# Rescheduling the tail of the last gate layer: Scalar and Vector engine order of gates, squares, norm roots and output scaling over the late column groups

A Trainium2 kernel in raw Bass, reviewed for correctness before it was run.

## The reference

~~~python
import math
import jax, jax.numpy as jnp
from jax import lax
import numpy as np
D_MODEL = 1024
BATCH = 1
SEQ = 1024
DEPTH = 2
PLE_DIM = 256
N_HEADS_DIFF = 4
DIFF_HEAD_DIM = 128
DIFF_HALF = DIFF_HEAD_DIM // 2
N_HEADS_FOX = 4
FOX_HEAD_DIM = 128
DIFF_W = N_HEADS_DIFF * DIFF_HEAD_DIM
FOX_W = N_HEADS_FOX * FOX_HEAD_DIM
MIX_W_EVEN = DIFF_W + FOX_W
EVEN_IN = 3 * DIFF_W + 3 * FOX_W + N_HEADS_FOX
Q_BLOCK = 128
GLA_HEADS = 4
GLA_DK = (D_MODEL // 2) // GLA_HEADS
GLA_DV = D_MODEL // GLA_HEADS
GLA_LOWRANK = 16
GLA_GATE_NORM = 16.0
GLA_CHUNK = 64
MIX_W_ODD = GLA_HEADS * GLA_DV
ODD_IN = 2 * GLA_HEADS * GLA_DK + 2 * GLA_HEADS * GLA_DV + GLA_LOWRANK
D_FF = 4 * D_MODEL
EPS = 1e-6
N_EVEN = (DEPTH + 1) // 2
N_ODD = DEPTH // 2
kernel_name = "hybrid_diff_fox_gla_trunk"
def rmsnorm(x, g):
    xf = x.astype(jnp.float32)
    y = xf * lax.rsqrt(jnp.mean(xf * xf, axis=-1, keepdims=True) + EPS)
    return (y * g.astype(jnp.float32)).astype(x.dtype)
def split_heads(t, n_heads):
    b, s, _ = t.shape
    return t.reshape(b, s, n_heads, -1).transpose(0, 2, 1, 3)
def merge_heads(t):
    b, h, s, d = t.shape
    return t.transpose(0, 2, 1, 3).reshape(b, s, h * d)
def split_cols(t, sizes):
    idx = [int(v) for v in np.cumsum(sizes)[:-1]]
    return jnp.split(t, idx, axis=-1)
def diff_attention(q, k, v, lam):
    b, h, s, _ = q.shape
    scale = DIFF_HALF ** -0.5
    q1, q2 = q[..., :DIFF_HALF] * scale, q[..., DIFF_HALF:] * scale
    k1, k2 = k[..., :DIFF_HALF], k[..., DIFF_HALF:]
    kpos = jnp.arange(s)
    def block(start):
        qb1 = lax.dynamic_slice_in_dim(q1, start, Q_BLOCK, axis=2)
        qb2 = lax.dynamic_slice_in_dim(q2, start, Q_BLOCK, axis=2)
        qpos = start + jnp.arange(Q_BLOCK)
        mask = kpos[None, :] <= qpos[:, None]
        s1 = jnp.einsum('bhqd,bhkd->bhqk', qb1, k1).astype(jnp.float32)
        s2 = jnp.einsum('bhqd,bhkd->bhqk', qb2, k2).astype(jnp.float32)
        a1 = jax.nn.softmax(jnp.where(mask, s1, -jnp.inf), axis=-1)
        a2 = jax.nn.softmax(jnp.where(mask, s2, -jnp.inf), axis=-1)
        w = (a1 - lam * a2).astype(v.dtype)
        return jnp.einsum('bhqk,bhkd->bhqd', w, v)
    out = lax.map(block, jnp.arange(s // Q_BLOCK) * Q_BLOCK)
    return out.transpose(1, 2, 0, 3, 4).reshape(b, h, s, -1)
def forgetting_attention(q, k, v, log_f):
    b, h, s, d = q.shape
    scale = d ** -0.5
    c = jnp.cumsum(log_f, axis=-1)
    kpos = jnp.arange(s)
    def block(start):
        qb = lax.dynamic_slice_in_dim(q, start, Q_BLOCK, axis=2)
        cb = lax.dynamic_slice_in_dim(c, start, Q_BLOCK, axis=2)
        qpos = start + jnp.arange(Q_BLOCK)
        mask = kpos[None, :] <= qpos[:, None]
        sc = jnp.einsum('bhqd,bhkd->bhqk', qb, k).astype(jnp.float32) * scale
        sc = sc + cb[..., :, None] - c[..., None, :]
        a = jax.nn.softmax(jnp.where(mask, sc, -jnp.inf), axis=-1)
        return jnp.einsum('bhqk,bhkd->bhqd', a.astype(v.dtype), v)
    out = lax.map(block, jnp.arange(s // Q_BLOCK) * Q_BLOCK)
    return out.transpose(1, 2, 0, 3, 4).reshape(b, h, s, d)
def gla_chunked(q, k, v, gk):
    b, h, s, dk = q.shape
    dv = v.shape[-1]
    L = GLA_CHUNK
    n = s // L
    def chunks(t):
        return t.reshape(b, h, n, L, t.shape[-1]).transpose(2, 0, 1, 3, 4)
    causal = jnp.arange(L)[:, None] >= jnp.arange(L)[None, :]
    def step(state, inp):
        qc, kc, vc, gc = inp
        bcum = jnp.cumsum(gc, axis=-2)
        o_inter = jnp.einsum('bhld,bhde->bhle', qc * jnp.exp(bcum), state)
        rel = bcum[:, :, :, None, :] - bcum[:, :, None, :, :]
        decay = jnp.exp(jnp.where(causal[:, :, None], rel, -jnp.inf))
        scores = jnp.einsum('bhid,bhjd,bhijd->bhij', qc, kc, decay)
        o_intra = jnp.einsum('bhij,bhjd->bhid', scores, vc)
        b_last = bcum[:, :, -1:, :]
        state = (jnp.exp(b_last[:, :, 0, :])[..., None] * state
                 + jnp.einsum('bhld,bhle->bhde', kc * jnp.exp(b_last - bcum), vc))
        return state, o_inter + o_intra
    s0 = jnp.zeros((b, h, dk, dv), jnp.float32)
    _, o = lax.scan(step, s0, (chunks(q), chunks(k), chunks(v), chunks(gk)))
    return o.transpose(1, 2, 0, 3, 4).reshape(b, h, s, dv)
def even_mixer(hn, w_in, b_f, lam_q1, lam_k1, lam_q2, lam_k2, g_sub, w_o, layer_idx):
    proj = hn @ w_in
    qa, ka, va, qb, kb, vb, fl = split_cols(
        proj, [DIFF_W, DIFF_W, DIFF_W, FOX_W, FOX_W, FOX_W, N_HEADS_FOX])
    lam_init = 0.8 - 0.6 * math.exp(-0.3 * layer_idx)
    f32 = jnp.float32
    lam = (jnp.exp(jnp.sum(lam_q1.astype(f32) * lam_k1.astype(f32)))
           - jnp.exp(jnp.sum(lam_q2.astype(f32) * lam_k2.astype(f32))) + lam_init)
    oa = diff_attention(split_heads(qa, N_HEADS_DIFF), split_heads(ka, N_HEADS_DIFF),
                        split_heads(va, N_HEADS_DIFF), lam)
    oa = rmsnorm(oa, g_sub) * (1.0 - lam_init)
    log_f = jax.nn.log_sigmoid((fl + b_f).astype(f32)).transpose(0, 2, 1)
    ob = forgetting_attention(split_heads(qb, N_HEADS_FOX), split_heads(kb, N_HEADS_FOX),
                              split_heads(vb, N_HEADS_FOX), log_f)
    o = jnp.concatenate([merge_heads(oa), merge_heads(ob).astype(oa.dtype)], axis=-1)
    return o @ w_o
def odd_mixer(hn, w_in, w_gk, b_gk, g_onorm, w_o):
    proj = hn @ w_in
    q, k, v, g, gl = split_cols(
        proj, [GLA_HEADS * GLA_DK, GLA_HEADS * GLA_DK, GLA_HEADS * GLA_DV,
               GLA_HEADS * GLA_DV, GLA_LOWRANK])
    f32 = jnp.float32
    gk = jax.nn.log_sigmoid((gl @ w_gk + b_gk).astype(f32)) / GLA_GATE_NORM
    o = gla_chunked(split_heads(q.astype(f32), GLA_HEADS) * (GLA_DK ** -0.5),
                    split_heads(k.astype(f32), GLA_HEADS),
                    split_heads(v.astype(f32), GLA_HEADS),
                    split_heads(gk, GLA_HEADS))
    o = rmsnorm(o, g_onorm).astype(hn.dtype)
    o = merge_heads(o) * jax.nn.silu(g)
    return o @ w_o
def mlp_sq_relu(hn, w_up, w_down):
    return jnp.square(jax.nn.relu(hn @ w_up)) @ w_down
def setup_inputs(seed: int = 0) -> dict:
    key = jax.random.key(seed)
    ks = jax.random.split(key, 32)
    def nrm(k, shape, scale):
        return jax.random.normal(k, shape, jnp.float32) * scale
    def gain(k, shape):
        return 1.0 + 0.02 * jax.random.normal(k, shape, jnp.float32)
    return {
        "x": nrm(ks[0], (BATCH, SEQ, D_MODEL), 1.0),
        "p": nrm(ks[1], (DEPTH, BATCH, SEQ, PLE_DIM), 1.0),
        "norm_mix": gain(ks[2], (DEPTH, D_MODEL)),
        "norm_mlp": gain(ks[3], (DEPTH, D_MODEL)),
        "norm_ple": gain(ks[4], (DEPTH, D_MODEL)),
        "norm_final": gain(ks[5], (D_MODEL,)),
        "even_w_in": nrm(ks[6], (N_EVEN, D_MODEL, EVEN_IN), D_MODEL ** -0.5),
        "even_b_f": jax.random.uniform(ks[7], (N_EVEN, N_HEADS_FOX), jnp.float32, 1.0, 4.0),
        "lam_q1": nrm(ks[8], (N_EVEN, DIFF_HALF), 0.1),
        "lam_k1": nrm(ks[9], (N_EVEN, DIFF_HALF), 0.1),
        "lam_q2": nrm(ks[10], (N_EVEN, DIFF_HALF), 0.1),
        "lam_k2": nrm(ks[11], (N_EVEN, DIFF_HALF), 0.1),
        "diff_subln": gain(ks[12], (N_EVEN, DIFF_HEAD_DIM)),
        "even_w_o": nrm(ks[13], (N_EVEN, MIX_W_EVEN, D_MODEL), MIX_W_EVEN ** -0.5),
        "odd_w_in": nrm(ks[14], (N_ODD, D_MODEL, ODD_IN), D_MODEL ** -0.5),
        "odd_w_gk": nrm(ks[15], (N_ODD, GLA_LOWRANK, GLA_HEADS * GLA_DK), GLA_LOWRANK ** -0.5),
        "odd_b_gk": nrm(ks[16], (N_ODD, GLA_HEADS * GLA_DK), 0.1),
        "gla_onorm": gain(ks[17], (N_ODD, GLA_DV)),
        "odd_w_o": nrm(ks[18], (N_ODD, MIX_W_ODD, D_MODEL), MIX_W_ODD ** -0.5),
        "w_up": nrm(ks[19], (DEPTH, D_MODEL, D_FF), D_MODEL ** -0.5),
        "w_down": nrm(ks[20], (DEPTH, D_FF, D_MODEL), D_FF ** -0.5),
        "w_ple_gate": nrm(ks[21], (DEPTH, D_MODEL, D_MODEL), D_MODEL ** -0.5),
        "w_ple_proj": nrm(ks[22], (DEPTH, PLE_DIM, D_MODEL), PLE_DIM ** -0.5),
    }
def reference(x, p, norm_mix, norm_mlp, norm_ple, norm_final,
              even_w_in, even_b_f, lam_q1, lam_k1, lam_q2, lam_k2, diff_subln, even_w_o,
              odd_w_in, odd_w_gk, odd_b_gk, gla_onorm, odd_w_o,
              w_up, w_down, w_ple_gate, w_ple_proj):
    h = x
    for i in range(DEPTH):
        j = i // 2
        hn = rmsnorm(h, norm_mix[i])
        if i % 2 == 0:
            h = h + even_mixer(hn, even_w_in[j], even_b_f[j], lam_q1[j], lam_k1[j],
                               lam_q2[j], lam_k2[j], diff_subln[j], even_w_o[j], i)
        else:
            h = h + odd_mixer(hn, odd_w_in[j], odd_w_gk[j], odd_b_gk[j],
                              gla_onorm[j], odd_w_o[j])
        h = h + mlp_sq_relu(rmsnorm(h, norm_mlp[i]), w_up[i], w_down[i])
        gate = jax.nn.sigmoid(rmsnorm(h, norm_ple[i]) @ w_ple_gate[i])
        h = h + gate * (p[i] @ w_ple_proj[i])
    return rmsnorm(h, norm_final)
_drawn_inputs = setup_inputs
def setup_inputs(seed=0):
    import zlib
    import numpy as np
    out = dict(_drawn_inputs(seed))
    spreads = {}
    factors = {'norm_ple': 49.634,
     'norm_final': 7.282,
     'lam_k1': 8.0,
     'lam_q2': 8.0,
     'diff_subln': 5.114,
     'odd_b_gk': 3.101,
     'gla_onorm': 30.901,
     'norm_mlp': 2.786}
    for name, (base, spread) in spreads.items():
        noise = np.random.default_rng([zlib.crc32(name.encode()), seed]).standard_normal(out[name].shape)
        drawn = base * np.exp(spread * noise) if base else spread * noise
        out[name] = __import__('jax').numpy.asarray(drawn.astype(out[name].dtype))
    for name, factor in factors.items():
        out[name] = (out[name] * factor).astype(out[name].dtype)
    return out
~~~

## The kernel before

This version passed the check below.

Parts that the change does not touch are left out, as marked.

~~~python
from contextlib import ExitStack
import concourse.bass as bass
from concourse import mybir
from concourse.alu_op_type import AluOpType as ALU
F32 = mybir.dt.float32
F32R = mybir.dt.float32r
I32 = mybir.dt.int32
ACT = mybir.ActivationFunctionType
AX = mybir.AxisListType.X
ds = bass.ds
P = 128
D = 1024
SEQ = 1024
KT = D // P
HALF = SEQ // 2
NQT = SEQ // P
FF = 4 * D
CHUNKS = FF // HALF
UPS = HALF // P
FOLDED = CHUNKS - 1
PAIRS = KT // 2
BLOCKS = 7
HEADS = 8
DIFF_HEADS = 4
GLA_HEADS = 4
DK = 128
DV = 256
LOWRANK = 16
LEVELS = 7
EPS = 1e-6
SIG_MIX1 = 2 * KT
SIG_GATE1 = SIG_MIX1 + 4 * GLA_HEADS
LAM_INIT = 0.8 - 0.6 * 1.0
MASKED = -1.0e30
LOW_ROW = 32
GATE_ROWS = LOW_ROW + DIFF_HEADS
SUB_LAG = DIFF_HEADS
O_ORDER = [0, 1, 2, 4, 5, 6, 3, 7]
PANELS_MIX = 1 + 3 * HEADS
PANELS_MLP = UPS * CHUNKS + PAIRS
PANELS_LAYER = PANELS_MIX + KT + PANELS_MLP + 4 + KT
PANELS = 2 * PANELS_LAYER
LATE = 4
GROUPS_LATE = [(0, HALF), (HALF, HALF // 2), (HALF + HALF // 2, HALF // 2)]
LATE_UNITS = LATE * len(GROUPS_LATE)
FIRST_LATE = PANELS - LATE
LATE_SQUARES = 16 * 6 + 2 * (KT - LATE)
SCALED = {7: (0, 1), 8: (2, 3), 9: (4, 5), 10: (6, 7)}
def late_tile(k):
    return (KT - LATE + k % LATE,) + GROUPS_LATE[k // LATE]
GROUPS = [1 if i < 4 else 2 for i in range(NQT)]
GROUPS_HEAD = sum(GROUPS)
class Share:
    def __init__(self, counts, units):
        left = KT * units - sum(counts)
        assert left >= 0, left
        self.counts = list(counts[:-1]) + [counts[-1] + left]
        self.units = units
    def complete(self, point):
        return sum(self.counts[:point]) // KT
DIFF_SHARE = Share([4, 2] + [1, 1, 0, 1] * 4 + [1, 1, 3, 1] * 2 + [2, 1, 2, 1] + [7, 1, 3, 1], 6)
FOX_SHARE = Share([2, 1] + [1, 1, 0, 1] + [1, 1, 0, 2] * 2 + [1, 1, 0, 2] + [2, 1, 3, 1] * 3 + [2, 0, 3, 4], 6)
NO_SHARE = Share([0] * 34, 0)
WO_PLACES = {4 * i + 3: [i - 2] for i in range(2, NQT)}
WO_PLACES[4 * (NQT - 1) + 4] = [KT - 2]
GLA_SHARE = {n: Share(c, n) for n, c in {
    8: [8] + [4, 3, 4, 3, 3, 3, 2, 1] + [2, 4] + [1] * 8 + [10, 9],
    12: [8] + [4, 4, 8, 3, 3, 2, 7, 1] + [6, 6] + [3] * 8 + [10, 10],
    6: [6] + [3, 3, 4, 8, 3, 5, 5, 0] + [3, 2] + [0] * 8 + [6, 0]}.items()}
GATES = {8: 0, 12: 4, 6: 6}
class Idx:
    def __init__(self, c, terms=()):
        self.c, self.terms = c, tuple(terms)
    def __add__(self, n):
        if isinstance(n, Idx):
            return Idx(self.c + n.c, self.terms + n.terms)
        return Idx(self.c + n, self.terms)
    def times(self, m):
        return Idx(self.c * m, [(k * m, r) for k, r in self.terms])
    def half(self):
        return Idx(self.c // 2, [(k // 2, r) for k, r in self.terms])
    @property
    def parity(self):
        assert all(k % 2 == 0 for k, _ in self.terms)
        return self.c % 2
    def at(self, add=0):
        v = self.c + add
        for k, r in self.terms:
            v = r * k + v
        return v
    def cols(self, n, scale=None, add=0):
        s = self.times(n if scale is None else scale)
        return ds(s.at(add), n)
# ... lines 94 to 122 left out
PLAN = [plan_layer(0), plan_layer(1)]
FOLD = [("A11", "B11", "A", True), ("S1", "T1", "D", True), ("A12", "B21", "A", False), ("S2", "T2", "B", True),
        ("S3", "T3", "E", True), ("S4", "B22", "D", False), ("A22", "T4", "E", True)]
W_BLOCK = [f[0] for f in FOLD]
X_BLOCK = [f[1] for f in FOLD]
A_RAW = {"A11": 0, "A12": 1, "A21": 2, "A22": 3}
S_RAW = {"S1": 0, "S2": 1, "S3": 2, "S4": 3}
X_RAW = {"B11": 0, "B21": 2, "B12": 4, "B22": 5, "T1": 3, "T2": 3, "T3": 4, "T4": 6}
LOAN = {(0, 0): "B11", (0, 1): "B12", (1, 0): "B21", (1, 1): "B22"}
# ... lines 132 to 136 left out
def build_trunk(nc, x_t, p_t, panels, pairs, gains, b_f, lam_vec, g_sub, w_gk, b_gk, g_on, out_t):
    m_dram = nc.dram_tensor("level_masks", [P, 8 * P], F32, kind="Internal").ap()
    h_dram = nc.dram_tensor("h_spill", [KT, P, SEQ], F32, kind="Internal").ap()
    ctx = ExitStack()
    with ctx:
        def overlay(*groups):
            made = {}
            for group in groups[1:]:
                with ExitStack() as inner:
                    for name, shape, dt in group:
                        made[name] = inner.enter_context(nc.sbuf_tensor(name, shape, dt))
            for name, shape, dt in groups[0]:
                made[name] = ctx.enter_context(nc.sbuf_tensor(name, shape, dt))
            return made
        def sb(name, shape, dt=F32):
            return ctx.enter_context(nc.sbuf_tensor(name, shape, dt))
        def sem(name):
            return ctx.enter_context(nc.semaphore(name))
# ... lines 155 to 214 left out
        QS = 0
        ONE, NEGLAM = 8, 9
        GSUB, BF, BGK, GON = 10, 11, 12, 16
        LAM1, LAM2 = 18, 19
        NEG, L, RL = 20, 24, 28
        C2 = 32
        SEL = 36
        EB = 40
        EPSC = 60
        MARK = 50
        gemm_ps = ctx.enter_context(nc.psum_tensor("gemm_ps", [P, 2, HALF], F32))
        s_ps = ctx.enter_context(nc.psum_tensor("s_ps", [P, 2, SEQ], F32))
        to_ps = ctx.enter_context(nc.psum_tensor("to_ps", [P, SEQ], F32))
        BANK = {"A": s_ps[:, 0, 0:HALF], "B": s_ps[:, 0, HALF:SEQ], "D": s_ps[:, 1, 0:HALF], "E": s_ps[:, 1, HALF:SEQ]}
# ... lines 229 to 293 left out
        def late_lo(k):
            return a_hi[:, LATE + k]
        def late_bank(n):
            return s_ps[:, n // 2, n % 2 * HALF:n % 2 * HALF + GROUPS_LATE[n][1]]
        def group_cols(t, n):
# ... lines 299 to 302 left out
        def _(sp):
# ... lines 304 to 367 left out
            for n, (c, size) in enumerate(GROUPS_LATE):
                for o in range(0, KT, 2):
                    sp.wait_ge(final_ready, KT * n + o + 2)
                    sp.dma_start(out_t[o:o + 2, :, c:c + size].rearrange("a p n -> p a n"),
                                 h[:, o:o + 2, c:c + size]).then_inc(out_stored, 16)
            sp.wait_ge(out_stored, 16 * KT // 2 * len(GROUPS_LATE))
        @block.tensor
        def _(pe):
# ... lines 376 to 379 left out
            def norm_sums(n):
                for half in range(2):
                    pe.wait_ge(sq_added, 16 * n + 15 + half)
                    nc.tensor.matmul(s_ps[:, 0, half_cols(half)], ones[:], sumsq[:, half], start=True,
                                     stop=True).then_inc(norm_sum, 1)
            def unit(p, half, hi, lo, x_base=None, k_order=range(KT), places=range(KT), half_major=False):
                s, u = p.parity, p.times(2) + half
# ... lines 387 to 397 left out
                if KT - 1 in places:
                    last.then_inc(unit_ready, 1)
            def panel(p, hi, lo, x_base=None, norm=None, k_order=range(KT), begun=0, half_major=False):
                for half in range(2):
# ... lines 402 to 732 left out
        def _(gp):
# ... lines 734 to 790 left out
            for layer, st in enumerate(PLAN):
# ... lines 792 to 856 left out
                def spill(o):
                    gp.wait_ge(h_ready, o.times(2).at(2))
                    gp.dma_start(h_dram[o.cols(1)].rearrange("a p n -> p (a n)"),
                                 h[:, o.cols(1)].rearrange("p a n -> p (a n)")).then_inc(h_spilled, 16)
# ... lines 861 to 864 left out
            for k in range(LATE_UNITS - 1):
                n, size = k // LATE, late_tile(k)[2]
                gp.wait_ge(sq_ready, LATE_SQUARES + k + 1)
                gp.wait_ge(sq_added, LATE_SQUARES + k)
                out = group_cols(sumsq[:], n)
                nc.gpsimd.tensor_tensor(out, out, zs[:, k % 2, 0:size], ALU.add).then_inc(sq_added, 1)
        @block.scalar
        def _(act):
            steps = Chain(act, a_step)
            A = nc.scalar.activation
            eps = colc[:, EPSC:EPSC + 1]
            def w_hi(p):
# ... lines 877 to 879 left out
                if not (isinstance(p.at(), int) and p.at() < 2):
                    act.wait_ge(unit_ready, p.times(2).at(-2))
                A(whi[:, p.parity], wraw[:, p.parity], ACT.Copy).then_inc(w_hi_ready, 1)
            def finish(n, o, half, next_hi):
# ... lines 884 to 887 left out
                if next_hi is not None:
                    A(next_hi[:, o.cols(1), half_cols(half)].rearrange("p a n -> p (a n)"), src, ACT.Copy,
                      scale=gcol[:, o.cols(1, add=KT * n)]).then_inc(x_hi_ready, 1)
                A(zs[:, half], src, ACT.Square).then_inc(sq_ready, 1)
            def ln_exp_tables():
                nc.scalar.preload_act_table_set("natural_log_exp_and_others")
            def norm_root_of(n):
                for half in range(2):
                    act.wait_ge(norm_sum, 2 * n + half + 1)
                    r = rstd[:, half_cols(half)]
                    A(r, s_ps[:, 0, half_cols(half)], ACT.Ln, scale=1.0 / D, bias=eps).then_inc(norm_ms, 1)
                    act.wait_ge(norm_ms, 2 * n + half + 1)
                    A(r, r, ACT.Exp, scale=-0.5).then_inc(norm_root, 1)
            def taker(share, first, work):
                taken = [0]
                def take(point):
                    for u in range(taken[0], share.complete(point)):
                        work(first + u // 2, u)
# ... lines 906 to 927 left out
            def split_gates(hd):
                A(cm[0:GATE_ROWS], c_row[0:GATE_ROWS], ACT.Copy,
                  scale=colc[0:GATE_ROWS, hd.cols(1, add=SEL - DIFF_HEADS)]).then_inc(cm_hi_ready, 1)
            def split_o(src, o, halves=(0, 1)):
                for half in halves:
# ... lines 933 to 935 left out
            def attention(hd, diff, share, following, next_diff):
# ... lines 937 to 953 left out
                if not diff:
                    A(v_t[:], o_raw[:, hd.cols(1, scale=1, add=-SUB_LAG)].rearrange("p a n -> p (a n)"),
                      ACT.Square).then_inc(sub_sq, 1)
                if last_head:
                    act.wait_ge(unit_ready, 2 * PLAN[0]["wo"])
                done = 0
                for i in range(NQT):
# ... lines 961 to 963 left out
                    if diff:
                        n, c = (i + 1) * P, C2 + 2 * (i % 2) + 1
                        act.wait_ge(coef_ready, hd.times(NQT).at(i + 1))
                        A(prob[:, 1, 0:n], prob[:, 1, 0:n], ACT.Copy, scale=colc[:, c:c + 1]).then_inc(scaled_ready, 1)
                    if ahead:
                        split_q(0)
# ... lines 970 to 986 left out
                    if i == 1 and not diff:
# ... lines 988 to 991 left out
                        act.wait_ge(sub_ms, hd.at(1 - SUB_LAG))
                        A(v_t[:], v_t[:], ACT.Exp, scale=-0.5).then_inc(sub_root, 1)
                    take(4 * i + 5)
                    if ahead:
# ... lines 996 to 1017 left out
            def output_gate(p, halves=(0, 1)):
                for half in halves:
                    act.wait_ge(unit_free, p.times(2).at(half + 1))
                    A(zs[:, half], zt[:, half], ACT.Sigmoid).then_inc(sig_ready, 1)
                ln_exp_tables()
            def gla_head(hd, share, first, following):
# ... lines 1024 to 1033 left out
                for e in range(LEVELS + 2):
                    act.wait_ge(dec_in, hd.times(LEVELS + 2).at(e + 1))
                    if e == LEVELS:
                        A(dec[:], b_cum[:], ACT.Exp)
                        A(colc[:, EB:EB + NQT], b_cum[:, P - 1:SEQ:P], ACT.Exp).then_inc(dec_exp, 1)
                    else:
                        A(dec[:], dec[:], ACT.Exp).then_inc(dec_exp, 1)
                    if e < LEVELS:
                        take(1 + e)
# ... lines 1043 to 1054 left out
                act.wait_ge(on_sum, hd.at(1))
                A(dec[:], s_ps[:, 0], ACT.Ln, scale=1.0 / DV, bias=eps).then_inc(on_ms, 1)
                act.wait_ge(on_ms, hd.at(1))
                A(dec[:], dec[:], ACT.Exp, scale=-0.5).then_inc(on_root, 1)
                take(len(share.counts))
            def pairs(count, body):
# ... lines 1061 to 1063 left out
            def rest_of_layer(layer):
# ... lines 1065 to 1071 left out
                norm_root_of(st["norm"] + 1)
                def square(c, o, half):
                    act.wait_ge(unit_free, 2 * (st["mlp"] + UPS * c + o) + half + 1)
                    if c and o == 0 and half == 0:
                        act.wait_ge(fold_done, BLOCKS * (PAIRS * folded_chunk(layer, c) - 1) + X_BLOCK.index("T3") + 1)
                    name, kk = LOAN[o % 2, half], o // 2
                    if c == FOLDED or name in ("B11", "B21"):
                        x = X_RAW[name] if c == FOLDED else X_BLOCK.index(name)
                        A(hid_hi[:, x, kk], zt[:, half], ACT.Square).then_inc(hid_hi_ready, 1)
                    A(hid_raw[:, X_RAW[name], kk], zt[:, half], ACT.Square).then_inc(raw_ready, 1)
                def block_hi(c, kk, name):
                    done = 8 * folded_chunk(layer, c) + 4 * kk
# ... lines 1084 to 1095 left out
                def w_blk_hi(c, q, j):
# ... lines 1097 to 1103 left out
                    else:
                        act.wait_ge(unit_ready, 2 * (st["mlp"] + UPS * c + 3 + j // 4) + 2)
                    src = w_sums[:, S_RAW[name]] if name in S_RAW else raw_blk(layer, q, name)
                    A(blk(whi, layer, j), src, ACT.Copy).then_inc(blk_hi_ready, 1)
# ... lines 1108 to 1160 left out
                    w_hi(Idx(st["down"] + q + 2))
                act.wait_ge(p_loaded, 16 * (layer + 1))
                A(a_hi[:, 4:6], p_raw[:], ACT.Copy).then_inc(p_hi_ready, 1)
                norm_root_of(st["norm"] + 2)
                def sigmoid(p, o, half):
                    act.wait_ge(unit_free, p.times(2).at(half + 1))
                    act.wait_ge(sq_added, (o.times(2) + (16 * (st["norm"] + 3) + half)).at(-1))
                    A(zs[:, half], zt[:, half], ACT.Sigmoid).then_inc(sig_ready, 1)
                def finish_gated(o, half):
                    act.wait_ge(h_ready, o.times(2).at(16 * layer + half + 1))
                    finish(st["norm"] + 3, o, half, a_hi if layer == 0 else None)
                def gate(o, weights=True):
                    p = o + (st["gate"] + 4)
                    for half in range(2):
                        sigmoid(p, o, half)
                        finish_gated(o, half)
                    if weights:
                        w_hi(p + 2)
                w_hi(Idx(st["gate"] + 2))
                for half in range(2):
                    sigmoid(Idx(st["gate"]), Idx(0), half)
                for j in range(1, 5):
                    w_hi(Idx(st["gate"] + 2 + j))
                for half in range(2):
                    finish_gated(Idx(0), half)
                if layer == 0:
                    gate(Idx(1))
                    with act.Fori(1, KT // 2 - 1) as i:
                        for s in range(2):
                            gate(Idx(s, [(2, i)]))
                    for o in (KT - 2, KT - 1):
                        gate(Idx(o))
                    ln_exp_tables()
                    norm_root_of(st["norm"] + 3)
                else:
                    for o in range(1, KT - LATE):
                        gate(Idx(o), o == 1)
                        if o > 1:
                            late_w_hi(o - 2)
            def late_w_hi(k):
                n = FIRST_LATE + k
                act.wait_ge(w_loaded[n % 2], 16 * (n // 2 + 1))
                act.wait_ge(unit_ready, 2 * (PLAN[1]["ple"] + 4))
                A(late_hi(k), wraw[:, n % 2].rearrange("p k m -> p (k m)"), ACT.Copy).then_inc(w_hi_ready, 1)
            def late_gates():
                for k in range(LATE_UNITS):
                    o, c, size = late_tile(k)
                    act.wait_ge(unit_free, 2 * FIRST_LATE + k + 1)
                    act.wait_ge(sq_added, LATE_SQUARES + k - 1)
                    A(zs[:, k % 2, 0:size], zt[:, k % 2, 0:size], ACT.Sigmoid).then_inc(sig_ready, 1)
                    if k + 2 < LATE:
                        late_w_hi(k + 2)
                    act.wait_ge(h_ready, 16 + 2 * (KT - LATE) + k + 1)
                    A(zs[:, k % 2, 0:size], h[:, o, c:c + size], ACT.Square).then_inc(sq_ready, 1)
                    if k == LATE + 2 or k == LATE_UNITS - 1:
                        ln_exp_tables()
                        for n in (0,) if k == LATE + 2 else range(1, len(GROUPS_LATE)):
                            c, size = GROUPS_LATE[n]
                            r = rstd[:, c:c + size]
                            act.wait_ge(norm_sum, 2 * 6 + n + 1)
                            A(r, late_bank(n), ACT.Ln, scale=1.0 / D, bias=eps).then_inc(norm_ms, 1)
                            act.wait_ge(norm_ms, 2 * 6 + n + 1)
                            A(r, r, ACT.Exp, scale=-0.5).then_inc(norm_root, 1)
            act.dma_start(h[:, 0, half_cols(0)], x_t[0, :, half_cols(0)]).then_inc(x_first, 16)
            for o in range(1, KT, 2):
                act.dma_start(h[:, o], x_t[o]).then_inc(x_loaded[o], 16)
            ln_exp_tables()
            w_hi(Idx(0))
            act.wait_ge(gains_loaded, 16)
            for o in range(KT):
                for half in range(2):
                    act.wait_ge(x_first if (o, half) == (0, 0) else x_loaded[o], 16)
                    finish(0, Idx(o), half, a_hi)
                if o == 0:
                    w_hi(Idx(1))
            act.wait_ge(gp_const, 1)
            A(ident_r[:], ident[:], ACT.Copy)
            A(mask_r[:], mask_f, ACT.Copy)
            act.wait_ge(const_ready, 1)
            A(negones_r[:], ones[:], ACT.Copy, scale=-1.0).then_inc(ph_ready, 1)
            w_hi(Idx(2))
            norm_root_of(0)
            act.wait_ge(const_ready, 2)
            A(colc[:, LAM1:LAM1 + 2], colc[:, LAM1:LAM1 + 2], ACT.Exp).then_inc(lam_exp, 1)
            w_hi(Idx(3))
            act.wait_ge(fl_ready, 1)
            log_sigmoid_part(prob[0:GATE_ROWS, 0], prob[0:GATE_ROWS, 1]).then_inc(fl_log, 1)
            w_hi(Idx(4))
            split_qk(Idx(0), True)
            w_hi(Idx(5))
            act.wait_ge(fl_done, 1)
            split_gates(Idx(DIFF_HEADS))
            for hd in range(DIFF_HEADS):
                attention(Idx(hd), True, DIFF_SHARE, True, hd < DIFF_HEADS - 1)
            for hd in range(DIFF_HEADS, HEADS):
                attention(Idx(hd), False, FOX_SHARE if hd < HEADS - 1 else NO_SHARE, hd < HEADS - 1, False)
            rest_of_layer(0)
            st = PLAN[1]
            w_hi(Idx(st["mix"] + 2))
            gk_logs(Idx(0))
            for j in range(4):
                w_hi(Idx(st["heads"] + 2 + j))
            gla_head(Idx(0), GLA_SHARE[8], Idx(st["heads"] + 4), True)
            with act.Fori(1, GLA_HEADS - 1) as i:
                hd = Idx(0, [(1, i)])
                steps.enter(i, 2, 1)
                gla_head(hd, GLA_SHARE[12], hd.times(6) + (st["heads"] + 2), True)
                steps.leave(GLA_HEADS - 2, 2)
            gla_head(Idx(3), GLA_SHARE[6], Idx(st["heads"] + 20), False)
            output_gate(Idx(st["heads"] + 23), (0,))
            act.wait_ge(unit_ready, 2 * st["wo"])
            for half in range(2):
                for o in range(KT):
# ... lines 1274 to 1283 left out
        def _(dve):
            steps = Chain(dve, v_step)
            V = nc.vector
# ... lines 1287 to 1298 left out
            def norm_scale(n):
                dve.wait_ge(norm_root, 2 * n + 2)
            def bank(half, rows=P):
                return gemm_ps[0:rows, half]
            def evacuate_raw(hd, u, src=None, weights=True):
                p = hd.times(3) + (PLAN[0]["heads"] + u // 2)
                half = u % 2
                src = bank(half) if src is None else src
                dve.wait_ge(unit_ready, p.times(2).at(half + 1))
                dst = (q_raw, k_raw, v_t)[u // 2][:, half_cols(half)]
                if u < 2:
                    V.scalar_tensor_tensor(dst, src, colc[:, hd.cols(1, add=QS)],
                                           rstd[:, half_cols(half)], ALU.mult, ALU.mult).then_inc(unit_free, 1)
                else:
                    V.tensor_tensor(dst, src, rstd[:, half_cols(half)], ALU.mult).then_inc(unit_free, 1)
                if half and weights:
                    w_lo(p + 2)
# ... lines 1316 to 1342 left out
            def taker(share, work):
                taken = [0]
                def take(point):
                    for u in range(taken[0], share.complete(point)):
                        work(u)
                        taken[0] += 1
                return take
            def attention(hd, diff, share, following, next_diff):
# ... lines 1351 to 1428 left out
                if last_head:
                    dve.wait_ge(o_evacuated, 4 * HEADS + 1)
                    split_o(o_raw, Idx(x_o + 2 * (KT - 1)), Idx(O_ORDER[KT - 1]))
            def log_sigmoid(x, t, scale):
                steps.link(V.scalar_tensor_tensor(t, x, 0.0, t, ALU.min, ALU.subtract))
                if scale != 1.0:
# ... lines 1435 to 1442 left out
            def evacuate_vqk(p, u):
                half = u % 2
                dst = (vg_t[:, 0], vg_t[:, 1], q_t[:], k_t[:])[u // 2][:, half_cols(half)]
                dve.wait_ge(unit_ready, p.times(2).at(half + 1))
                if u // 2 == 2:
                    V.scalar_tensor_tensor(dst, bank(half), DK ** -0.5, rstd[:, half_cols(half)], ALU.mult,
                                           ALU.mult).then_inc(unit_free, 1)
                else:
                    V.tensor_tensor(dst, bank(half), rstd[:, half_cols(half)], ALU.mult).then_inc(unit_free, 1)
                if half:
                    w_lo(p + 2)
            def evacuate_gate(hd, p, u):
                t, half = u // 2, u % 2
                dve.wait_ge(unit_ready, p.times(2).at(half + 1))
                V.tensor_tensor(zt[:, half], bank(half), rstd[:, half_cols(half)], ALU.mult).then_inc(unit_free, 1)
                if half:
                    for hf in range(2):
# ... lines 1460 to 1465 left out
            def keep_gate(p, u):
                half = u % 2
                dve.wait_ge(unit_ready, p.times(2).at(half + 1))
                V.tensor_tensor(zt[:, half], bank(half), rstd[:, half_cols(half)], ALU.mult).then_inc(unit_free, 1)
                if half:
                    for hf in range(2):
# ... lines 1472 to 1475 left out
            def last_gates(p):
# ... lines 1477 to 1480 left out
                def evacuate(half):
                    dve.wait_ge(unit_ready, p.times(2).at(half + 1))
                    V.tensor_tensor(zt[:, half], bank(half), rstd[:, half_cols(half)], ALU.mult).then_inc(unit_free, 1)
                def gate(half):
                    dve.wait_ge(sig_ready, SIG_GATE1 - 2 + half + 1)
                    steps.link(V.tensor_tensor(zt[:, half], zt[:, half], zs[:, half], ALU.mult))
# ... lines 1487 to 1589 left out
            def pairs(count, body, links=0):
                with dve.Fori(0, count // 2) as i:
# ... lines 1592 to 1594 left out
                    steps.leave(count // 2, links)
            def late_w_lo(k):
                n = FIRST_LATE + k
                dve.wait_ge(w_hi_ready, n + 1)
                V.tensor_tensor(late_lo(k), wraw[:, n % 2].rearrange("p k m -> p (k m)"), late_hi(k),
                                ALU.subtract).then_inc(w_lo_ready, 1)
            def rest_of_layer(layer):
                st = PLAN[layer]
                def wo(o):
                    for half in range(2):
                        u = (o + st["wo"]).times(2) + half
                        if half == 0:
                            dve.wait_ge(h_loaded[o.parity], (o.half() + 4 * layer).times(16).at(16))
                        dve.wait_ge(unit_ready, u.at(1))
                        V.tensor_tensor(tile_of(h, o, half), bank(half), tile_of(h, o, half),
                                        ALU.add).then_inc(unit_free, 1)
# ... lines 1611 to 1614 left out
                def relu(c, o, half):
                    n, raw = st["mlp"] + UPS * c + o, 2 * UPS * (CHUNKS * layer + c) + 2 * (o - 1) + half + 1
                    if raw > 0:
                        dve.wait_ge(raw_ready, raw)
                    dve.wait_ge(unit_ready, 2 * n + half + 1)
                    V.scalar_tensor_tensor(zt[:, half], bank(half), 0.0, rstd[:, half_cols(half)], ALU.max,
                                           ALU.mult).then_inc(unit_free, 1)
# ... lines 1622 to 1732 left out
                for q in range(PAIRS):
                    for i in range(2):
                        for half in range(2):
# ... lines 1736 to 1739 left out
                            else:
                                dve.wait_ge(unit_ready, 2 * (st["down"] + q) + half + 1)
                                V.tensor_tensor(out, bank(half), out, ALU.add).then_inc(unit_free, 1)
                            if t:
# ... lines 1744 to 1750 left out
                def gate_in(p, half):
                    dve.wait_ge(unit_ready, p.times(2).at(half + 1))
                    V.tensor_tensor(zt[:, half], bank(half), rstd[:, half_cols(half)], ALU.mult).then_inc(unit_free, 1)
                def gate_out(o, half):
                    g = o.times(2) + half
                    dve.wait_ge(sig_ready, g.at((0 if layer == 0 else SIG_GATE1) + 1))
                    steps.link(V.tensor_tensor(zt[:, half], zs[:, half], tile_of(pp, o, half), ALU.mult))
                    V.tensor_tensor(tile_of(h, o, half), tile_of(h, o, half), zt[:, half], ALU.add).then_inc(h_ready, 1)
                def next_lo(o, half):
                    if layer == 0:
                        split_lo(n, o, half, o.times(2) + (PLAN[1]["x_mix"] + half), a_hi, a_lo)
                def gate(o, weights=True):
                    p = o + (st["gate"] + 4)
                    for half in range(2):
# ... lines 1765 to 1775 left out
                for j in range(4):
                    for e in range(2):
                        o = 4 * (j % 2) + 2 * e
                        dve.wait_ge(unit_ready, 2 * (st["ple"] + j) + e + 1)
                        V.tensor_copy(pp[:, o:o + 2, half_cols(j // 2)],
                                      s_ps[:, 1 - e].rearrange("p (a n) -> p a n", n=HALF)).then_inc(unit_free, 1)
# ... lines 1782 to 1808 left out
            for o in range(KT):
                for half in range(2):
                    split_lo(0, Idx(o), half, Idx(2 * o + half), a_hi, a_lo)
                    dve.wait_ge(sq_ready, 2 * o + half + 1)
                    if o == 0:
                        V.tensor_copy(sumsq[:, half], zs[:, half]).then_inc(sq_added, 1)
                    else:
                        dve.wait_ge(sq_added, 2 * o + half - 1)
                        V.tensor_tensor(sumsq[:, half], sumsq[:, half], zs[:, half], ALU.add).then_inc(sq_added, 1)
                if o == 0:
                    w_lo(Idx(1))
# ... lines 1820 to 1830 left out
            F = GATE_ROWS
            for half in range(2):
                dve.wait_ge(unit_ready, half + 1)
                V.tensor_tensor(prob[0:F, 0, half_cols(half)], bank(half, F), rstd[0:F, half_cols(half)],
                                ALU.mult).then_inc(unit_free, 1)
# ... lines 1836 to 1852 left out
            split_qk(Idx(0), True)
            for u in range(4, 6):
                evacuate_raw(Idx(0), u)
            split_gates(Idx(DIFF_HEADS))
            for hd in range(DIFF_HEADS):
                attention(Idx(hd), True, DIFF_SHARE, True, hd < DIFF_HEADS - 1)
            dve.wait_ge(masks_stored, 16)
            for hd in range(DIFF_HEADS, HEADS):
                attention(Idx(hd), False, FOX_SHARE if hd < HEADS - 1 else NO_SHARE, hd < HEADS - 1, False)
            rest_of_layer(0)
            st = PLAN[1]
            norm_scale(st["norm"])
            for half in range(2):
                dve.wait_ge(unit_ready, 2 * st["mix"] + half + 1)
                V.tensor_tensor(gl_t[0:LOWRANK, half_cols(half)], bank(half, LOWRANK), rstd[0:LOWRANK, half_cols(half)],
                                ALU.mult).then_inc(unit_free, 1)
            V.tensor_copy(wgk_h[:], wgk_all[:, 0:DK]).then_inc(gk_w, 1)
            w_lo(Idx(st["mix"] + 2))
            V.memset(att[:], 0.0)
            steps.link(V.memset(resets[:], 1.0))
            steps.link(V.memset(resets[:, 0:SEQ:P], 0.0))
            dve.wait_ge(h_spilled, 16 * KT)
            gk_start(Idx(0))
            gk_cumulate(Idx(0))
            p = Idx(st["heads"])
            for u in range(8):
                evacuate_vqk(p + u // 2, u)
            dve.wait_ge(masks_loaded, 16)
            gla_head(Idx(0), GLA_SHARE[8], p + 4, True)
            with dve.Fori(1, GLA_HEADS - 1) as i:
                hd = Idx(0, [(1, i)])
                links = 2 + 1 + 1 + 1 + 8
                steps.enter(i, links, 1)
                gla_head(hd, GLA_SHARE[12], hd.times(6) + (st["heads"] + 2), True)
                steps.leave(GLA_HEADS - 2, links)
            gla_head(Idx(3), GLA_SHARE[6], p + 20, False)
            last_gates(p + 23)
            rest_of_layer(1)
            def final(n, tiles):
                c, size = GROUPS_LATE[n]
                dve.wait_ge(norm_root, 2 * 6 + n + 1)
                for o in tiles:
                    out = h[:, o, c:c + size]
                    V.scalar_tensor_tensor(out, out, gcol[:, 6 * KT + o:6 * KT + o + 1], rstd[:, c:c + size],
                                           ALU.mult, ALU.mult).then_inc(final_ready, 1)
            for k in range(LATE_UNITS):
                o, c, size = late_tile(k)
                z, out = zt[:, k % 2, 0:size], h[:, o, c:c + size]
                dve.wait_ge(unit_ready, 2 * FIRST_LATE + k + 1)
                V.tensor_tensor(z, gemm_ps[:, k % 2, 0:size], rstd[:, c:c + size], ALU.mult).then_inc(unit_free, 1)
                if k + 2 < LATE:
                    late_w_lo(k + 2)
                dve.wait_ge(sig_ready, SIG_GATE1 + 2 * (KT - LATE) + k + 1)
                steps.link(V.tensor_tensor(z, zs[:, k % 2, 0:size], pp[:, o, c:c + size], ALU.mult))
                V.tensor_tensor(out, out, z, ALU.add).then_inc(h_ready, 1)
                if k in SCALED:
                    final(0, SCALED[k])
            for n in range(1, len(GROUPS_LATE)):
                final(n, range(KT))
def kernel(**inputs):
    import numpy as np
    import concourse.bacc as bacc
    from concourse.bass_utils import run_bass_kernel_spmd
    a = {k: np.asarray(v) for k, v in inputs.items()}
    def panel(w):
        k, n = w.shape
        return w.reshape(k // P, P, n // P, P).transpose(2, 1, 0, 3).reshape(n // P, P, -1)
    def padded(w):
        return np.concatenate([w, np.zeros((w.shape[0], P - w.shape[1]), w.dtype)], axis=1)
    def twice(w):
        return np.concatenate([w, np.zeros((w.shape[0], LOW_ROW - w.shape[1]), w.dtype), w], axis=1)
    def down_pairs(w):
        t = w.reshape(-1, 2, 2, P, PAIRS, 2, P).transpose(0, 4, 3, 5, 2, 1, 6)
        return t.reshape(-1, P, D)
    def layer_tail(w_o, i):
        up, down = a["w_up"][i], a["w_down"][i]
        parts = [panel(w_o), panel(up), down_pairs(down[FOLDED * HALF:])]
        proj = a["w_ple_proj"][i].reshape(2, P, 2, HALF).transpose(2, 1, 0, 3).reshape(2, P, -1)
        gate = panel(a["w_ple_gate"][i])
        return parts + [gate[:1], proj, proj, gate[1:]]
    even, odd = a["even_w_in"][0], a["odd_w_in"][0]
    W = DIFF_HEADS * P
    cols = lambda w, c: panel(w[:, c:c + P])
    stream = [panel(padded(twice(even[:, 6 * W:])))]
    for hd in range(HEADS):
        base = (hd // DIFF_HEADS) * 3 * W + (hd % DIFF_HEADS) * P
        stream += [cols(even, base), cols(even, base + W), cols(even, base + 2 * W)]
    stream += layer_tail(a["even_w_o"][0], 0)
    stream += [panel(padded(odd[:, 6 * W:]))]
    def vqk(hd):
        v = 2 * W + hd * DV
        return [cols(odd, v), cols(odd, v + P), cols(odd, hd * DK), cols(odd, W + hd * DK)]
    def gate(hd):
        g = 4 * W + hd * DV
        return [cols(odd, g), cols(odd, g + P)]
    stream += vqk(0) + vqk(1) + gate(0) + vqk(2) + gate(1) + vqk(3) + gate(2) + gate(3)
    stream += layer_tail(a["odd_w_o"][0], 1)
    gains = [g for i in range(2) for g in (a["norm_mix"][i], a["norm_mlp"][i], a["norm_ple"][i])]
    arrays = {
        "x_t": a["x"][0].T.reshape(KT, P, SEQ),
        "p_t": a["p"][:, 0].transpose(0, 2, 1).reshape(2, 2, P, SEQ),
        "panels": np.concatenate(stream),
# ... lines 1955 to 1966 left out
    args = [nc.dram_tensor(k, v.shape, mybir.dt.from_np(v.dtype), kind="ExternalInput").ap()
            for k, v in arrays.items()]
    args.append(nc.dram_tensor("out_t", [KT, P, SEQ], F32, kind="ExternalOutput").ap())
# ... lines 1970 to 1974 left out
~~~

## The change

The tail runs twelve late units over three column groups and ends with the final norm. The change takes each group's inverse root as soon as its sum can be ready (`ROOTED = {5: 0, 9: 1, 11: 2}`) and spreads group 0's output scaling over units 6 to 11 while Vector would otherwise wait for a sigmoid. For the last two units, both gate evacuations and both sigmoids run before either gated add and square. This leaves one activation table switch after the last sigmoid and only the last group's root on the closing path.

~~~diff
--- before.py
+++ after.py
@@ -44,9 +44,10 @@
 GROUPS_LATE = [(0, HALF), (HALF, HALF // 2), (HALF + HALF // 2, HALF // 2)]
 LATE_UNITS = LATE * len(GROUPS_LATE)
 FIRST_LATE = PANELS - LATE
 LATE_SQUARES = 16 * 6 + 2 * (KT - LATE)
-SCALED = {7: (0, 1), 8: (2, 3), 9: (4, 5), 10: (6, 7)}
+SCALED = {6: (0,), 7: (1, 2), 8: (3,), 9: (4,), 10: (5, 6), 11: (7,)}
+ROOTED = {5: 0, 9: 1, 11: 2}
 def late_tile(k):
     return (KT - LATE + k % LATE,) + GROUPS_LATE[k // LATE]
 GROUPS = [1 if i < 4 else 2 for i in range(NQT)]
 GROUPS_HEAD = sum(GROUPS)
@@ -1202,26 +1203,37 @@
                 act.wait_ge(w_loaded[n % 2], 16 * (n // 2 + 1))
                 act.wait_ge(unit_ready, 2 * (PLAN[1]["ple"] + 4))
                 A(late_hi(k), wraw[:, n % 2].rearrange("p k m -> p (k m)"), ACT.Copy).then_inc(w_hi_ready, 1)
             def late_gates():
-                for k in range(LATE_UNITS):
-                    o, c, size = late_tile(k)
+                def gate(k):
+                    size = late_tile(k)[2]
                     act.wait_ge(unit_free, 2 * FIRST_LATE + k + 1)
                     act.wait_ge(sq_added, LATE_SQUARES + k - 1)
                     A(zs[:, k % 2, 0:size], zt[:, k % 2, 0:size], ACT.Sigmoid).then_inc(sig_ready, 1)
+                def square(k):
+                    o, c, size = late_tile(k)
+                    act.wait_ge(h_ready, 16 + 2 * (KT - LATE) + k + 1)
+                    A(zs[:, k % 2, 0:size], h[:, o, c:c + size], ACT.Square).then_inc(sq_ready, 1)
+                def root(n):
+                    c, size = GROUPS_LATE[n]
+                    r = rstd[:, c:c + size]
+                    ln_exp_tables()
+                    act.wait_ge(norm_sum, 2 * 6 + n + 1)
+                    A(r, late_bank(n), ACT.Ln, scale=1.0 / D, bias=eps).then_inc(norm_ms, 1)
+                    act.wait_ge(norm_ms, 2 * 6 + n + 1)
+                    A(r, r, ACT.Exp, scale=-0.5).then_inc(norm_root, 1)
+                for k in range(LATE_UNITS - 2):
+                    gate(k)
                     if k + 2 < LATE:
                         late_w_hi(k + 2)
-                    act.wait_ge(h_ready, 16 + 2 * (KT - LATE) + k + 1)
-                    A(zs[:, k % 2, 0:size], h[:, o, c:c + size], ACT.Square).then_inc(sq_ready, 1)
-                    if k == LATE + 2 or k == LATE_UNITS - 1:
-                        ln_exp_tables()
-                        for n in (0,) if k == LATE + 2 else range(1, len(GROUPS_LATE)):
-                            c, size = GROUPS_LATE[n]
-                            r = rstd[:, c:c + size]
-                            act.wait_ge(norm_sum, 2 * 6 + n + 1)
-                            A(r, late_bank(n), ACT.Ln, scale=1.0 / D, bias=eps).then_inc(norm_ms, 1)
-                            act.wait_ge(norm_ms, 2 * 6 + n + 1)
-                            A(r, r, ACT.Exp, scale=-0.5).then_inc(norm_root, 1)
+                    square(k)
+                    if k in ROOTED:
+                        root(ROOTED[k])
+                for k in (LATE_UNITS - 2, LATE_UNITS - 1):
+                    gate(k)
+                for k in (LATE_UNITS - 2, LATE_UNITS - 1):
+                    square(k)
+                root(ROOTED[LATE_UNITS - 1])
             act.dma_start(h[:, 0, half_cols(0)], x_t[0, :, half_cols(0)]).then_inc(x_first, 16)
             for o in range(1, KT, 2):
                 act.dma_start(h[:, o], x_t[o]).then_inc(x_loaded[o], 16)
             ln_exp_tables()
@@ -1894,20 +1906,31 @@
                 for o in tiles:
                     out = h[:, o, c:c + size]
                     V.scalar_tensor_tensor(out, out, gcol[:, 6 * KT + o:6 * KT + o + 1], rstd[:, c:c + size],
                                            ALU.mult, ALU.mult).then_inc(final_ready, 1)
-            for k in range(LATE_UNITS):
+            def take(k):
+                _, c, size = late_tile(k)
+                dve.wait_ge(unit_ready, 2 * FIRST_LATE + k + 1)
+                if k > 1:
+                    dve.wait_ge(h_ready, 16 + 2 * (KT - LATE) + k - 1)
+                V.tensor_tensor(zt[:, k % 2, 0:size], gemm_ps[:, k % 2, 0:size], rstd[:, c:c + size],
+                                ALU.mult).then_inc(unit_free, 1)
+                if k + 2 < LATE:
+                    late_w_lo(k + 2)
+                if k in SCALED:
+                    final(0, SCALED[k])
+            def add_gated(k):
                 o, c, size = late_tile(k)
                 z, out = zt[:, k % 2, 0:size], h[:, o, c:c + size]
-                dve.wait_ge(unit_ready, 2 * FIRST_LATE + k + 1)
-                V.tensor_tensor(z, gemm_ps[:, k % 2, 0:size], rstd[:, c:c + size], ALU.mult).then_inc(unit_free, 1)
-                if k + 2 < LATE:
-                    late_w_lo(k + 2)
                 dve.wait_ge(sig_ready, SIG_GATE1 + 2 * (KT - LATE) + k + 1)
                 steps.link(V.tensor_tensor(z, zs[:, k % 2, 0:size], pp[:, o, c:c + size], ALU.mult))
                 V.tensor_tensor(out, out, z, ALU.add).then_inc(h_ready, 1)
-                if k in SCALED:
-                    final(0, SCALED[k])
+            for k in range(LATE_UNITS):
+                take(k)
+                if k < LATE_UNITS - 2:
+                    add_gated(k)
+            for k in (LATE_UNITS - 2, LATE_UNITS - 1):
+                add_gated(k)
             for n in range(1, len(GROUPS_LATE)):
                 final(n, range(KT))
 def kernel(**inputs):
     import numpy as np
~~~

## The check

The check is the build for the chip, then a run in the instruction-level simulator with its race detector on. The run must end, and the outputs must be finite and agree with the reference within bounds. The ways it can end:

A. it passes
B. a data race: two accesses to the same memory (SBUF, PSUM or DRAM) that nothing orders, a PSUM bank conflict among them
C. a semaphore race: a wait that different increments can meet, or an increment or clear that is not ordered with a wait and can change what the wait sees
D. deadlock or hang: instructions wait on each other for ever, whether the build finds the cycle, the simulator stops, or the run times out
E. NaN or inf turns up in an output or on the way
F. wrong values: finite, but they differ from the reference by more than the check allows
G. a read of memory that was never written or still holds another tile's data, or an access out of bounds
H. the build refuses the kernel: no space, an operand or instruction that the hardware rules do not allow, or a check of the builder such as low-precision accumulation
I. the chip stops the program with an error

## The review, before the run

**Numbers.** `LATE_UNITS` is 12 and `LATE_SQUARES` is 104. Units 0–3, 4–7 and 8–11 cover groups 0, 1 and 2. `h_ready` reaches 24+k+1 after unit k's add.

**zt.** `take(k)` overwrites `zt[k%2]`, which Scalar's `gate(k-2)` and Vector's `add_gated(k-2)` use.
- Vector has already passed `sig_ready` for k-2, so the sigmoid's read is finished.
- In the old order, waiting for sigmoid k-1 also proved add k-2 complete, because Scalar squared k-2 first.
- That proof is lost only for `take(11)`, since Vector has not yet waited for sigmoid 10. The new `dve.wait_ge(h_ready, 16 + 2 * (KT - LATE) + k - 1)` asks for 34 there, which is add 9. The gap is closed.
- The producing add always precedes the wait in Vector's program, so the self-wait cannot hang.

**zs.** `gate(10)` waits `sq_added` 113, which is GpSimd's add 8. `gate(11)` waits 114, which is add 9.
- Neither depends on square 10, so both sigmoids can precede both squares.
- `square(10)` and `square(11)` wait `h_ready` 35 and 36, after Vector has read each sigmoid.
- GpSimd's add 10 reads `zs[0]` while `square(11)` writes `zs[1]`.
- Nothing overwrites `zs[1]` after the last square, which GpSimd's loop leaves out.

**rstd.** Each root overwrites gate-norm columns that `take` reads.
- Root 0 follows gates 0–3, root 1 follows gates 4–7, and root 2 follows gates 8–11.
- Each gate waited for the matching `unit_free`, so every old read is finished. The three column ranges are disjoint.
- Ln to Exp is ordered by `norm_ms` 13, 14 and 15.

**h and output scaling.** `final(0, …)` waits `norm_root` 13. That follows `square(5)`, hence `h_ready` 30, which covers every group-0 add and square.
- Root 1 follows `h_ready` 34 and root 2 follows 36, which covers groups 1 and 2.
- `SCALED` lists tiles 0–7 once each, in order, all before group 1. SP's thresholds `KT * n + o + 2` therefore still name the right tiles.

**Deadlock at root 0.** Vector blocks in `take(6)` on root 0. The evacuation has already incremented `unit_free`, so PE can reach unit 8.
- Root 0 needs the group-0 sum, which needs adds 0–3. Squares up to 5 precede it.
- A hang needs PE to issue that sum only after unit 9, or to wait for an add beyond 5.

**Deadlock at root 1.** Scalar holds `gate(10)` behind root 1.
- `take(10)` needs unit 10, which needs `take(8)`. `take(11)` needs unit 11, which needs `take(9)`. Neither needs Scalar's gate 10.
- PE can finish all units and issue sum 1 from adds 4–7. GpSimd can supply adds up to 9.
- Two early evacuations fit two `zt` halves and two `gemm_ps` banks.

**PSUM.** `late_bank` places the three sums in three different banks, apart from `gemm_ps`. The Trainium skill page "PSUM — Partial Sum Buffer" forbids two engines on the same bank and quadrant at once. Moving a root earlier does not make it share a bank with another sum.

**Counts.** `sig_ready`, `sq_ready`, `unit_free` and `h_ready` each still get twelve increments in unit order. `norm_ms` and `norm_root` get three each. `late_w_hi` and `late_w_lo` still run for k+2 = 2 and 3.

**Tables and numerics.** `ln_exp_tables()` now precedes each root, and the next sigmoid switches back as before. The arithmetic is unchanged, so no new rounding or NaN source appears. Shapes, dtypes and allocations are unchanged.

**Least trusted place.** The Tensor engine's late norm sums are not shown. Previously roots 1 and 2 both came after square 11. If PE waited for add 10 before issuing sum 1, root 1 would now block `gate(10)` for ever. The separate per-group `norm_sum` waits in the old Scalar code suggest separate sums, each with its own wait.

Chances: A 86%, B 3%, C 1%, D 7%, E 0.5%, F 1%, G 0.5%, H 0.5%, I 0.5%.
Forecast: A

## The result

The version passed the check. It also gave the right result on a Trainium2 chip.

## An earlier try

An earlier version of this change failed with a data race:

~~~text
RaceCondition: Single-core race (core 0)
WRITE(zt) without proper synchronization with prior op READ(zt) which is DVE instruction #2447, but this WRITE is only synchronized with DVE instructions through #2446.
Prior Instruction I-24613 : DVE TensorTensor wait:S[v_step]>=156 out=[dt.float32@h_set+5888:[[8192, 128], [1, 256]]] in=[dt.float32@h_set+5888:[[8192, 128], [1, 256]], dt.float32@zt_set+512:[[1024, 128], [1, 256]]] op=AluOpType.add  update:S[h_ready]++1
Current Instruction I-24620 : DVE TensorTensor wait:S[unit_ready]>=328 out=[dt.float32@zt_set+512:[[1024, 128], [1, 256]]] in=[dt.float32@gemm_ps_set+512:[[1024, 128], [1, 256]], dt.float32@rstd_set+768:[[1024, 128], [1, 256]]] op=AluOpType.mult  update:S[unit_free]++1
~~~

From that version to this one:

~~~diff
--- before.py
+++ after.py
@@ -1904,18 +1904,20 @@
                 c, size = GROUPS_LATE[n]
                 dve.wait_ge(norm_root, 2 * 6 + n + 1)
                 for o in tiles:
                     out = h[:, o, c:c + size]
                     V.scalar_tensor_tensor(out, out, gcol[:, 6 * KT + o:6 * KT + o + 1], rstd[:, c:c + size],
                                            ALU.mult, ALU.mult).then_inc(final_ready, 1)
             def take(k):
                 _, c, size = late_tile(k)
                 dve.wait_ge(unit_ready, 2 * FIRST_LATE + k + 1)
+                if k > 1:
+                    dve.wait_ge(h_ready, 16 + 2 * (KT - LATE) + k - 1)
                 V.tensor_tensor(zt[:, k % 2, 0:size], gemm_ps[:, k % 2, 0:size], rstd[:, c:c + size],
                                 ALU.mult).then_inc(unit_free, 1)
                 if k + 2 < LATE:
                     late_w_lo(k + 2)
                 if k in SCALED:
                     final(0, SCALED[k])
             def add_gated(k):
                 o, c, size = late_tile(k)
                 z, out = zt[:, k % 2, 0:size], h[:, o, c:c + size]
~~~

## Which parts matter

Each of these was run through the same check:

- the change without its part at lines 1211 to 1223 (from `if k + 2 < LATE:`) of the kernel before: deadlocked ("DeadlockException: Deadlock detected! / simulate(): machine quiescent with 12 timeline(s) still parked — deadlock: /   core 0 I-13277: parked on SemWait { wait: SyncWait { sync_type: semaphore, id: 103, ant_name: Some("w_lo_ready"), wait_mode: sem_ge_imm, wait_value: Some(161), wait_reg: None }, receive_overhead_ns: 12 }")

## Why

**zt at unit 11 is the place the runs decide.** `take(k)` overwrites `zt[:, k % 2, 0:size]`, which `add_gated(k - 2)` reads in its last add.

- From `take(2)` to `take(10)`, Vector has passed the sigmoid wait of unit k-1. Scalar issues that sigmoid only after `square(k-2)`, which waits for `h_ready` of add k-2. So add k-2 is known to be complete.
- At the tail, `take(10)` and `take(11)` follow `add_gated(9)` with no gated add between them. The last sigmoid waited for is 9, which proves only add 8.

The earlier try failed exactly there. `PANELS` is 162, so `FIRST_LATE` is 158 and `unit_ready]>=328` is 316 + 11 + 1, which is `take(11)`. The prior read of `zt_set+512` has `h_set+5888`, which is tile 5 at column 768, so it is the add of unit 9. The detector found the write ordered one instruction short of it.

The repair is `dve.wait_ge(h_ready, 16 + 2 * (KT - LATE) + k - 1)`. At k = 11 it asks for 34, the count after add 9. That add precedes the wait in Vector's own code, so the wait can stall Vector until the add completes but cannot hang it. For smaller k, the argument above and the detector's silence on earlier takes both say the wait adds nothing.

**Vector's wait on root 0.** In code order Vector runs `add_gated(5)`, then `take(6)`, whose `final(0, ...)` waits for `norm_root` 13. Scalar issues root 0 after `square(5)`, which waits for add 5 and no later add. Starting `SCALED` at 5, or moving root 0 to 6, would put the add that the root needs behind Vector's wait. Both would hang by reading (not run).

**Scalar's wait on root 1.** Scalar places root 1 after `square(9)` and before `gate(10)`. Vector places `take(10)` and `take(11)` before `add_gated(10)`, so both units are evacuated without sigmoid 10. Scalar then waits for `norm_sum` 14. The passing run shows that the Tensor engine supplies it without add 10.

**zs.** `gate(10)` and `gate(11)` ask for `sq_added` 113 and 114, which are GpSimd's adds 8 and 9. They do not need squares 10 and 11. Each late square waits for its own `h_ready` (35, 36), after Vector has read the sigmoid from the same half.

**rstd.** Each root follows all four gates of its group, and each gate has waited for that unit's `unit_free`. The old scale has been read before it is replaced.

**The run with the part at lines 1211 to 1223 left out.** By the diff, `late_gates` then defines `gate` and never calls it, so Scalar never issues `late_w_hi(2)`. In Vector's code `late_w_lo(2)` sits in `take(0)`, after the evacuation. It waits for `w_hi_ready` 161, which nothing will supply. The reported wait, `w_lo_ready` 161, is the next link: it needs the increment of `late_w_lo(2)`. The message does not name the parked engine.

**Not settled.** That run shows only that this part carries the loop body. It does not test the root positions, the split of the last two units or the `SCALED` placement one by one. The Tensor engine's late code is not printed, so its order is known only from the pass.

## On a chip

This version gave the right result on a Trainium2 chip; that run does not settle other timings. The Trainium skill's "PSUM — Partial Sum Buffer" page says the chip does not arbitrate bank collisions, so it is up to `late_bank` and the semaphores to keep the sums apart. Whether the earlier try would have gone wrong on the chip is not shown.

## The review in hindsight

The forecast was right, and the deciding step was the right one: "That proof is lost only for `take(11)`, since Vector has not yet waited for sigmoid 10." The race report of the earlier try names the same pair, the add of unit 9 and the evacuation of unit 11. The review also computed 34 for the new wait and noted that the producing add comes first in Vector's program, which closes both the race and the self-hang.

It traced the old, indirect ordering through Scalar's square, so it knew what the reordering had removed and did not stop at the presence of a new wait.

One step was weaker. For root 1 it wrote that the separate `norm_sum` waits "suggest separate sums, each with its own wait". Separate waits on the Scalar side do not tell when the Tensor engine issues each sum. The review kept this as its least trusted place and gave deadlock as a whole 7%; the run closed it.

## What to carry to other kernels

When a reordering lets an engine issue several units ahead, list every ordering that used to come indirectly through another engine's waits. Check each buffer reuse on the same engine too: the earlier try raced between two Vector instructions in program order. Work out with numbers which increment the last wait proves, because here it was one instruction short and only at the last unit.
